# A change to a kernel

A Trainium2 kernel in raw Bass for eight cores. Each change is traced through the code before it is run; then its result is given, and at the end why.

## The inputs

From the reference program:

~~~python
D_MODEL = 1024
BATCH = 1
SEQ = 512
DEPTH = 1
DEC_BATCH = 1
DEC_SEQ = 32
PAST_LEN = 512
CHUNK = 64
EPS = 1e-6
GLA_HEADS = 4
GLA_DK = 128
GLA_DV = 256
GLA_RANK = 16
GLA_TAU = 16.0
SWA_HEADS = 16
SWA_KV_HEADS = 2
SWA_HD = 64
SWA_GROUP = SWA_HEADS // SWA_KV_HEADS
WINDOW = 128
WIN_CHUNKS = WINDOW // CHUNK
D_FF = 2816
GLA_QK_W = GLA_HEADS * GLA_DK
GLA_V_W = GLA_HEADS * GLA_DV
SWA_Q_W = SWA_HEADS * SWA_HD
SWA_KV_W = SWA_KV_HEADS * SWA_HD
SPLITS = (GLA_QK_W, GLA_QK_W, GLA_V_W, GLA_V_W, GLA_RANK,
          SWA_Q_W, SWA_KV_W, SWA_KV_W, D_MODEL, D_MODEL)
IN_W = sum(SPLITS)
kernel_name = "hybrid_gla_swa_macaron_stream_step"
_drawn_inputs = setup_inputs
def setup_inputs(seed: int = 0) -> dict:
    key = jax.random.key(seed)
    ks = jax.random.split(key, 24)
    f32 = jnp.float32
    def nrm(k, shape, scale):
        return jax.random.normal(k, shape, f32) * scale
    L = DEPTH
    return {
        "x_prompt": nrm(ks[0], (BATCH, SEQ, D_MODEL), 1.0),
        "x_sample": nrm(ks[1], (DEC_BATCH, DEC_SEQ, D_MODEL), 1.0),
        "state_gla": nrm(ks[2], (L, DEC_BATCH, GLA_HEADS, GLA_DK, GLA_DV), 1.0),
        "cache_swa_k": nrm(ks[3], (L, DEC_BATCH, WINDOW, SWA_KV_HEADS, SWA_HD), 1.0),
        "cache_swa_v": nrm(ks[4], (L, DEC_BATCH, WINDOW, SWA_KV_HEADS, SWA_HD), 1.0),
        "norm_ffn1": 1.0 + nrm(ks[5], (L, D_MODEL), 0.02),
        "w_ffn1_in": nrm(ks[6], (L, D_MODEL, 2 * D_FF), D_MODEL ** -0.5),
        "w_ffn1_out": nrm(ks[7], (L, D_FF, D_MODEL), D_FF ** -0.5),
        "norm_mix": 1.0 + nrm(ks[8], (L, D_MODEL), 0.02),
        "w_in": nrm(ks[9], (L, D_MODEL, IN_W), D_MODEL ** -0.5),
        "w_gla_gate_up": nrm(ks[10], (L, GLA_RANK, GLA_QK_W), GLA_RANK ** -0.5),
        "b_gla_gate": nrm(ks[11], (L, GLA_QK_W), 0.1),
        "gla_norm": 1.0 + nrm(ks[12], (L, GLA_DV), 0.02),
        "swa_sinks": nrm(ks[13], (L, SWA_HEADS), 0.5),
        "w_branch_gla": nrm(ks[14], (L, GLA_V_W, D_MODEL), GLA_V_W ** -0.5),
        "w_branch_swa": nrm(ks[15], (L, SWA_Q_W, D_MODEL), SWA_Q_W ** -0.5),
        "w_out": nrm(ks[16], (L, D_MODEL, D_MODEL), D_MODEL ** -0.5),
        "norm_ffn2": 1.0 + nrm(ks[17], (L, D_MODEL), 0.02),
        "w_ffn2_in": nrm(ks[18], (L, D_MODEL, 2 * D_FF), D_MODEL ** -0.5),
        "w_ffn2_out": nrm(ks[19], (L, D_FF, D_MODEL), D_FF ** -0.5),
        "norm_final": 1.0 + nrm(ks[20], (D_MODEL,), 0.02),
    }
def setup_inputs(seed=0):
    import zlib
    import numpy as np
    out = dict(_drawn_inputs(seed))
    spreads = {}
    factors = {'norm_ffn1': 4.602,
     'gla_norm': 53.244,
     'swa_sinks': 200.0,
     'norm_ffn2': 20.745,
     'norm_final': 25.809,
     'w_branch_swa': 20.127}
    for name, (base, spread) in spreads.items():
        noise = np.random.default_rng([zlib.crc32(name.encode()), seed]).standard_normal(out[name].shape)
        drawn = base * np.exp(spread * noise) if base else spread * noise
        out[name] = __import__('jax').numpy.asarray(drawn.astype(out[name].dtype))
    for name, factor in factors.items():
        out[name] = (out[name] * factor).astype(out[name].dtype)
    return out
~~~

## The kernel

This version passes the check below. Parts that the changes do not touch are left out, as marked.

~~~python
from contextlib import ExitStack
import concourse.bass as bass
from concourse import mybir
import numpy as np
ALU = mybir.AluOpType
ACT = mybir.ActivationFunctionType
F32 = mybir.dt.float32
F32R = mybir.dt.float32r
AX_X = mybir.AxisListType.X
NCORES = 8
P = 128
D = 1024
KD = D // P
NP, NS = 512, 32
T = NP
OWN = NP // NCORES
PRE = T - OWN
NO = OWN + NS
DFF = 2816
KF = DFF // P
EPS = 1e-6
GH, GDK, GDV, GRANK = 4, 128, 256, 16
GTAU = 16.0
SH, SKV, SHD, WIN = 16, 2, 64, 128
SG = SH // SKV
KEYS_O, KEYS_S = WIN + OWN, WIN + NS
# ... lines 27 to 31 left out
C_GQ, C_GK, C_GV, C_GR, C_GLR = 0, 512, 1024, 2048, 3072
C_SQ, C_SK, C_SV, C_GA, C_GB = 3088, 4112, 4240, 4368, 5392
# ... lines 34 to 36 left out
K_LM = 2 * P
# ... lines 38 to 45 stand in the diff
NSTEP = STEPS_O + STEPS_S
NG = G_SINK + 2 * NSTEP
FO_SPLIT = ((0, 8), (8, 7), (15, 7))
UC = KD * P
BC = 512
KT_UNIT = UC // BC
NB = D // BC
HB = BC // 2
NF2 = DFF // HB
def mixing_order():
    o = []
    def u(*names_and_steps):
        o.extend(("u", n) if isinstance(n, str) else n for n in names_and_steps)
    u("GLR0", ("RS", 0), "SK0", "SV0", ("XI", 0))
    u("GK0", ("XI", 1), ("VK", 0), ("LG", 0), "SQ0.0", ("SP", 0), "SQ0.1", "SQ0.2")
    u("GK1", ("LA", 0), ("LG", 1), "SQ0.3", ("DE", 0), ("SP", 1), "SQ1.0", "SQ1.1", ("QT", 0), ("KD", 0))
# ... lines 62 to 74 stand in the diff
    u("GV5", ("VT", 4), "GB1.3", "GA0.0", ("TH", 1), "GA0.1")
# ... lines 76 to 82 left out
MIX_ORDER = mixing_order()
# ... lines 84 to 90 stand in the diff
def program_order():
    steps, unit, block = [], 0, 0
    def add(kind, name, n_units=0):
# ... lines 94 to 113 left out
    for kind, name in MIX_ORDER:
# ... lines 115 to 136 left out
STEPS, N_UNITS = program_order()
NATIVE_PARTS = {"BS": (1, 3), "BG": (1, 3), "WO": (1, 3), "F2I": (3,)}
NATIVE = {units[0] for kind, name, units, b in STEPS if kind in NATIVE_PARTS and name[1] in NATIVE_PARTS[kind]}
SPLIT_RANK = [sum(v not in NATIVE for v in range(u + 1)) for u in range(N_UNITS)]
PARTED = {kind for kind, name, units, b in STEPS if kind not in ("F1I",) and isinstance(name, tuple)}
PARTS = {kind: 1 + max(name[1] for k, name, _, _ in STEPS if k == kind) for kind in PARTED}
# ... lines 143 to 150 left out
U_MIX = 2 * KF + len(FO_SPLIT) * KD
# ... lines 152 to 158 left out
    bank, before, last, count = [], [], {}, [0, 0]
# ... lines 160 to 165 left out
        last[i] = b
    return bank, before
BANK, BEFORE = bank_order()
RAW, RAW_GROWN = 4, (2, 3, 2)
WPARTS, WPARTS_LATE = 4, 2
AHEAD, AHEAD_LATE, AHEAD_DVE = 3, 5, 3
def slots(grow, none=()):
    found, last, turns, free, size = [], {}, {}, [], 0
# ... lines 174 to 184 left out
        last[s] = u
    return found
U_GROW = UNITS_OF["GB", 1][2], UNITS_OF["GA", 0][2], UNITS_OF["BG", 0][0]
FREED_BY = (("AV", NSTEP - 1), ("LV", GH - 1), ("PS", GH - 1))
U_LATE = UNITS_OF["BS", 0][0]
RAW_SLOT = slots({0: RAW, **dict(zip(U_GROW, RAW_GROWN))})
PART_SLOT = slots({0: WPARTS, U_LATE: WPARTS_LATE}, NATIVE)
def low_on_pool(u):
    full = u < U_MIX or (u < U_F2I and "." not in MIX_UNITS[u - U_MIX])
    return full or (u < U_LATE and u % 2 == 0)
# ... lines 195 to 203 left out
    return found
# ... lines 205 to 213 stand in the diff
        class Region:
            def __init__(self, start, size):
                self.at, self.end = start, start + size
            def place(self, name, shape, dt=F32):
                size = (int(np.prod(shape[1:])) * 4 + 31) // 32 * 32
                assert self.at + size <= self.end, (name, self.at + size - self.end)
                t = nc.alloc_sbuf_tensor_at(name, shape, dt, offset=self.at)
                self.at += size
                return t
        start = (nc.sbuf_base + 63) // 64 * 64
        whole = Region(start, nc.sbuf_usable_end - start)
        raw = [whole.place(f"raw{s}", [P, UC]) for s in range(RAW)]
        wH = [whole.place(f"wH{s}", [P, UC], F32R) for s in range(WPARTS)]
        wL = [whole.place(f"wL{s}", [P, UC], F32R) for s in range(WPARTS)]
        tab = whole.place("tab", [P, NK])
        vec = whole.place("vec", [P, NG])
        rstd = whole.place("rstd", [P, T])
        sqsum = whole.place("sqsum", [P, T])
# ... lines 232 to 248 stand in the diff
        hH = whole.place("hH", [P, KD, T], F32R)
        hL = whole.place("hL", [P, KD, T], F32R)
# ... lines 251 to 258 left out
        GO = r.at
# ... lines 260 to 265 left out
        LATE1 = r.at
# ... lines 267 to 274 stand in the diff
        cvc = r.place("cvc", [P, P])
# ... lines 276 to 279 left out
        probs = r.place("probs", [P, 2, SKV, KEYS_O])
        pts = r.place("pts", [P, 2, SKV, 2, P])
        qg = r.place("qg", [P, GH, NO])
        kg = r.place("kg", [P, GH, NO])
        bo = r.place("bo", [P, GH, NO])
# ... lines 285 to 300 stand in the diff
        LEV = r.at
# ... lines 302 to 309 stand in the diff
        r = Region(H, HSIZE)
# ... lines 311 to 322 left out
        hid2 = Region(HID2, HID + HIDSIZE - HID2).place("hid2", [P, KF, 2, NO], F32R)
# ... lines 324 to 330 stand in the diff
        mx, rden = small[:, 26:28], small[:, 28:30]
        nmax, esum, den, negsink = (small[:, 30 + 2 * NSTEP * i:30 + 2 * NSTEP * (i + 1)] for i in range(4))
# ... lines 333 to 335 left out
        s_const = sem("s_const")
# ... lines 337 to 339 left out
        s_wH = sem("s_wH")
        s_low_pool = sem("s_low_pool")
        s_low_dve = sem("s_low_dve")
        s_unit = sem("s_unit")
        s_att = sem("s_att")
# ... lines 345 to 349 left out
        s_h = sem("s_h")
# ... lines 351 to 358 left out
        s_tanh = sem("s_tanh")
# ... lines 360 to 365 stand in the diff
        s_kde = sem("s_kde")
# ... lines 367 to 370 left out
        s_A = sem("s_A")
        s_srs = sem("s_srs")
        s_obn = sem("s_obn")
# ... lines 374 to 379 stand in the diff
        s_y = sem("s_y")
        s_out = sem("s_out")
        def parted(u):
            return (s_low_pool if low_on_pool(u) else s_low_dve), LOW_RANK[u]
# ... lines 384 to 386 left out
        def parts(u):
            return wH[PART_SLOT[u][0]], wL[PART_SLOT[u][0]]
        def emptied(kind, name, blocks=1):
            return s_free, BLOCK_OF[kind, name] + blocks
        attention = [(kind, name) for kind, name, units, _ in STEPS if not units and kind not in NO_BLOCK]
        def filled(kind, name):
            if (kind, name) in UNITS_OF:
                return s_unit, UNITS_OF[kind, name][-1] + 1
            return s_att, attention.index((kind, name)) + 1
# ... lines 396 to 402 stand in the diff
            return OWN if f == OWN // 2 else NO
        def attention_shape(s):
            return (KEYS_O, OWN) if s < STEPS_O else (KEYS_S, NS)
        block = ctx.enter_context(nc.Block())
        @block.sync
        def _(sp):
            def load(u):
                s, prev, _ = RAW_SLOT[u]
                n = unit_cols(u)
                if u < 2 * KF:
                    src = w_f1i[u]
                elif u < U_MIX:
                    k, part = divmod(u - 2 * KF, len(FO_SPLIT))
# ... lines 416 to 422 stand in the diff
                    sp.wait_ge(s_unit, prev + 1)
                elif prev is not None:
                    sp.wait_ge(*parted(prev))
                elif s >= RAW:
                    grown = [i for i in range(len(RAW_GROWN)) if s >= RAW + sum(RAW_GROWN[:i])][-1]
# ... lines 428 to 430 left out
            for i in range(KD // 2):
                if i < 2:
                    load(i)
                sp.dma_start(xT[:, 2 * i:2 * i + 2, :], x_in[:, 2 * i:2 * i + 2, :]).then_inc(s_x[i], 16)
            for u in range(2, N_UNITS):
                load(u)
# ... lines 437 to 447 stand in the diff
                    pool.tensor_tensor(low[:, 0:n], raw[RAW_SLOT[u][0]][:, 0:n], high[:, 0:n].bitcast(F32),
                                       ALU.subtract).then_inc(s_low_pool, 1)
        @block.tensor
        def _(pe):
            def mm(out, lhsT, rhs, start=True, stop=True):
                return pe.matmul(out, lhsT, rhs, start=start, stop=stop, skip_group_check=True)
            def bank_free(b):
                if BEFORE[b] is not None:
                    pe.wait_ge(s_free, BEFORE[b] + 1)
                return banks[BANK[b]]
# ... lines 458 to 462 left out
            def full_block(b, units, xH, xL, split=((0, KD),), ready=None):
                out = bank_free(b)
                last = split[-1][0] + split[-1][1]
                for u, (k0, n) in zip(units, split):
                    pe.wait_ge(*parted(u))
                    for k in range(k0, k0 + n):
                        if ready is not None:
                            pe.wait_ge(ready[0], ready[1] + k + 1)
                        m = three(out[:, :], u, k - k0, xH[:, k], xL[:, k], k == 0, k == last - 1)
                    m.then_inc(s_unit, 1)
# ... lines 473 to 504 left out
            def norm(n):
                pe.wait_ge(s_acc, (KD - 1) * (n + 1))
                if n:
                    pe.wait_ge(s_rstd, n)
                mm(norm_bank[:, :], ones, sqsum[:, :]).then_inc(s_nrm, 1)
# ... lines 510 to 526 left out
            for kind, name, units, b in STEPS:
# ... lines 528 to 532 left out
                elif kind == "F1O":
# ... lines 534 to 543 stand in the diff
                    part, last = name[1], name[1] == PARTS[kind] - 1
                    half = min(part * NB // (KD // KT_UNIT), NB - 1)
                    k0 = part * KT_UNIT
                    x, x32, ready = {
# ... lines 548 to 583 left out
                elif kind == "VK":
                    pe.wait_ge(*emptied("SV", 0))
                    out = bank_free(b)
                    for i, (c, n) in enumerate(((0, WIN), (WIN, OWN), (KEYS_O, NS))):
                        m = pe.transpose(out[0:n, i * P:(i + 1) * P], vw[:, c:c + n], ident)
# ... lines 589 to 596 stand in the diff
# ... lines 597 to 599 left out
                    m.then_inc(s_att, 1)
# ... lines 601 to 617 left out
                elif kind == "SC":
# ... lines 619 to 622 left out
                    else:
                        q, k = qs[:, 4 * (name - STEPS_O):4 * (name - STEPS_O) + 4, :], kst_s
                        pe.wait_ge(*emptied("QT", name - STEPS_O))
                    pe.wait_ge(s_kst, 1)
                    mm(bank_free(b)[:, 0:SKV * keys], q.rearrange("p j t -> p (j t)"),
# ... lines 628 to 634 stand in the diff
                            m = pe.transpose(out[0:n, (2 * g + i) * P:(2 * g + i + 1) * P],
                                             probs[:, name % 2, g, i * WIN:i * WIN + n], ident)
                    m.then_inc(s_att, 1)
                elif kind == "AV":
                    keys, rest = attention_shape(name)
                    pe.wait_ge(*emptied("PR", name))
# ... lines 641 to 654 stand in the diff
                    for h in range(GH):
                        m = mm(out[0:NO, h * NO:(h + 1) * NO], kg[:, h], qg[:, h])
                    m.then_inc(s_att, 1)
# ... lines 658 to 669 left out
                elif kind == "OX":
                    pe.wait_ge(s_A, name + 1)
                    pe.wait_ge(*emptied("KT", 0))
                    pe.wait_ge(*emptied("VT", 2 * name + 1, 2))
                    pe.wait_ge(*emptied("PS", name))
# ... lines 675 to 685 stand in the diff
            def link(ins):
                nonlocal links
                links += 1
                ins.then_inc(s_act, 1)
                act.wait_ge(s_act, links)
            def split(u):
                if u in NATIVE:
                    return
                s, prev, _ = PART_SLOT[u]
                n = unit_cols(u)
                act.wait_ge(*arrived(u))
                if prev is not None:
# ... lines 698 to 703 stand in the diff
                    act.wait_ge(s_acc, (KD - 1) * n + k - 2)
                act.activation(sqs[:, k % 2, :] if k else sqsum[:, :], xT[:, k], ACT.Square).then_inc(s_sq, 1)
            def all_rstd(n):
                act.wait_ge(s_nrm, n + 1)
                link(act.activation(rstd[:, :], norm_bank[:, :], ACT.Ln, scale=1.0 / D, bias=eps))
                act.activation(rstd[:, :], rstd[:, :], ACT.Exp, scale=-0.5).then_inc(s_rstd, 1)
# ... lines 710 to 716 stand in the diff
# ... lines 717 to 719 left out
            for kind, name, units, b in STEPS:
# ... lines 721 to 753 left out
# ... lines 754 to 760 stand in the diff
                        act.dma_start(kst_s[rows, g, 0:WIN], cache_kT[rows, :]).then_inc(s_mixin, 16)
                    act.dma_start(gla_row[:, :], rows_gla).then_inc(s_gla_row, 16)
                elif kind == "VK":
                    act.wait_ge(*emptied("SV", 0))
# ... lines 765 to 794 left out
                elif kind == "OQ":
                    act.wait_ge(*emptied("OX", name))
                    link(act.activation(junk[:, 0:GDV], ob[:, name], ACT.Square, accum_out=ssq[0:NO, name:name + 1]))
                elif kind == "GN":
# ... lines 799 to 806 stand in the diff
                    act.wait_ge(*emptied(gate, NB - 1))
                    act.activation(dst[:, :], src[:, :], ACT.Tanh, scale=0.5).then_inc(s_gate, 1)
# ... lines 809 to 811 left out
        def _(dve):
            links = 0
            def link(ins):
                nonlocal links
                links += 1
                ins.then_inc(s_dve, 1)
                dve.wait_ge(s_dve, links)
            def empty(ins, b):
                ins.then_inc(s_free, 1)
                dve.wait_ge(s_free, b + 1)
            def copy(dst, src):
                return dve.tensor_scalar(dst, src, 1.0, None, ALU.mult)
# ... lines 824 to 858 left out
            def gather(dst, src, last=None):
# ... lines 860 to 865 stand in the diff
# ... lines 866 to 869 left out
            for kind, name, units, b in STEPS:
# ... lines 871 to 883 left out
                if kind == "NM":
                    if name == 0:
                        dve.wait_ge(s_rstd, 1)
                    elif name == 1:
# ... lines 888 to 895 left out
                        link(normed(slice(OWN, NO), slice(S0, W0)))
# ... lines 897 to 904 stand in the diff
                        dve.tensor_tensor(xsum, xsq[:, 0:1], xsq[:, 1:2], ALU.add).then_inc(s_xsum, 1)
# ... lines 906 to 959 left out
# ... lines 960 to 972 stand in the diff
                            m = copy(kst_s[rows, g, WIN:KEYS_S], kT[rows, KEYS_O:NWIN])
# ... lines 974 to 1031 left out
                elif kind == "VT":
# ... lines 1033 to 1035 left out
                                    out[:, 0:(NT - 1) * P].rearrange("p (t d) -> p t d", d=P))
# ... lines 1037 to 1043 stand in the diff
                    kept = smax[:, name % 2, 0:SKV * keys].rearrange("p (g k) -> p g k", g=SKV)
# ... lines 1045 to 1052 left out
                    link(dve.tensor_reduce(mx, kept, AX_X, ALU.max))
# ... lines 1054 to 1078 stand in the diff
                    for i, f in enumerate(LEVELS):
# ... lines 1080 to 1089 left out
                elif kind == "GX":
                    dve.wait_ge(s_ge, 1)
                    for i, f in enumerate(LEVELS):
                        n = level_tokens(f)
# ... lines 1094 to 1111 stand in the diff
                    dve.tensor_tensor(alev[0:NO, 0, 0:first], out[0:NO, 0:first], tab[0:NO, K_LM:K_LM + first],
# ... lines 1113 to 1117 left out
                    for i, f in enumerate(LEVELS):
                        n = level_tokens(f)
                        late = A[0:NO, name, 0:n].rearrange("p (a t f) -> p a t f", t=2, f=f)[:, :, 1, :]
                        m = dve.tensor_tensor(late, late,
                                              alev[0:NO, i, 0:n // 2].rearrange("p (a f) -> p a f", f=f), ALU.add)
# ... lines 1123 to 1135 stand in the diff
                    link(dve.scalar_tensor_tensor(out=ob[:, :, :], in0=ob[:, :, :], scalar=0.5,
# ... lines 1137 to 1149 left out
def core_table(core):
# ... lines 1151 to 1156 left out
        c[:, K_LM + w * i:K_LM + w * (i + 1)] = (s // (2 * f) == np.arange(w)[None, :] // f) & (s % (2 * f) < f)
# ... lines 1158 to 1165 stand in the diff
def tiles(w):
# ... lines 1167 to 1182 stand in the diff
            q, part = int(name[2]), int(name[4])
            units.append(block_units(own[kind][:, q * BC:(q + 1) * BC])[part])
    return np.stack(units)
def ffn1_units(w_in, w_out):
    first = np.stack([tiles(w_in[:, c0 + j * P:c0 + (j + 1) * P]).reshape(P, UC)
                      for j in range(KF) for c0 in (0, DFF)])
    return first, np.stack([tiles(w_out[:, k * P:(k + 1) * P]).reshape(P, KF * P) for k in range(KD)])
def ffn2_units(w_in, w_out):
    units = []
    first = [block_units(np.concatenate([w_in[:, c0 + j * HB:c0 + (j + 1) * HB] for c0 in (0, DFF)], axis=1))
             for j in range(NF2)]
# ... lines 1194 to 1197 left out
def vector_columns(norm_ffn1, norm_mix, norm_ffn2, b_gate, sinks):
    cols = [v.reshape(-1, P).T for v in (norm_ffn1, norm_mix, norm_ffn2, b_gate)]
    heads = sinks.reshape(SKV, SG)
    for s in range(NSTEP):
# ... lines 1202 to 1208 stand in the diff
    import concourse.bacc as bacc
# ... lines 1210 to 1215 left out
         w_ffn2_out, norm_final))
# ... lines 1217 to 1226 stand in the diff
    shared = {n: np.ascontiguousarray(v) for n, v in shared.items()}
    maps = []
    for core in range(NCORES):
# ... lines 1230 to 1232 left out
        x[PRE - core * OWN:T] = x_prompt[0, 0:(core + 1) * OWN]
# ... lines 1234 to 1240 stand in the diff
    res = run_bass_kernel_spmd(nc, maps, core_ids=list(range(NCORES))).results
    def cache(c):
        return np.ascontiguousarray(c.T).reshape(1, 1, WIN, SKV, SHD)
    last = res[NCORES - 1]
    y = [np.asarray(r["out_0"]) for r in res]
# ... lines 1246 to 1251 stand in the diff
~~~

## The check

Each version is built for the chip and then run in the instruction-level simulator with its race detector on. The run must end, and the outputs must be finite and agree with the reference within bounds. A version can fail by a data race, a semaphore race, a deadlock, NaN or inf, wrong values, a read of memory that it has not written, or a refusal by the build. The simulator fills memory that was never written with NaN and refuses most reads of bytes that still belong to an earlier tile. The race detector takes semaphore waits and drains, with what follows from them, as order. Queue order serves between TensorE's matmuls and transposes, except in the row-tile case below; on another engine it does not order a compute instruction's write after an earlier compute instruction's read, whatever the distance. It also counts as data races, when nothing orders them, two engines on one PSUM bank and 32-partition quadrant, reads included; two matmuls from different row tiles of one tiling mode into one bank and quadrant; and two Pool instructions in which different Q7 cores both read or both write the same 16 partitions, the cores being counted from each operand's start partition. A wait on an engine's compute instruction covers its earlier compute instructions. Most reads of SBUF or PSUM bytes last written under another tensor's name are refused, padding included.

## Change 1, to the kernel above

~~~diff
--- before.py
+++ after.py
@@ -38,8 +38,9 @@
 K_WIN = K_LM + NLV * (NO // 2)
 K_RST = K_WIN + KEYS_O
 K_PRE = K_RST + T
-K_OWN, K_SAM, K_EPS, K_1 = K_PRE + 1, K_PRE + 2, K_PRE + 3, K_PRE + 4
-NK = K_PRE + 5
+K_KEEP, K_FIRST, K_EPS, K_1 = K_PRE + 1, K_PRE + 2, K_PRE + 3, K_PRE + 4
+K_ROWS = K_PRE + 5
+NK = K_ROWS + NO
 MASKED = -1e30
 G_FFN1, G_MIX, G_FFN2, G_BG, G_SINK = 0, 8, 16, 24, 28
 STEPS_O, STEPS_S = SG // 2, 2
@@ -62,13 +63,13 @@
     u("GK2", ("LA", 1), ("LG", 2), "SQ1.2", ("DE", 1), ("SP", 2), ("PT", 0), "SQ1.3", "GQ0.0", ("QT", 1), ("KD", 1))
     u("GK3", ("LA", 2), ("LG", 3), "GQ0.1", ("DE", 2), ("SP", 3), ("PT", 1), ("SC", 0), "GQ0.2", ("SC", 1), ("EX", 0),
       "GQ0.3", ("KD", 2))
-    u("GV0", ("PR", 0), ("GT", 0), "GR0.0", ("EX", 1), ("AV", 0), ("LA", 3), ("PT", 2), ("SC", 2), "GR0.1", ("DE", 3),
-      ("PR", 1), ("EX", 2), "GR0.2", ("OT", 0), ("SC", 3), ("KD", 3))
-    u("GV1", ("VT", 0), ("AV", 1), ("PR", 2), "GR0.3", ("EX", 3), ("PT", 3), ("OT", 1), "GR1.0", ("AV", 2), ("GP", 0),
-      ("PR", 3), ("SC", 4), "GR1.1", ("GE", 0), ("OT", 2), ("EX", 4))
-    u("GV2", ("VT", 1), ("AV", 3), ("SC", 5), ("PR", 4), "GR1.2", ("GX", 0), ("OT", 3), ("EX", 5), ("PS", 0), "GR1.3",
-      ("AV", 4), "GB0.0", ("PR", 5))
-    u("GV3", ("VT", 2), ("OT", 4), ("DG", 0), ("KT", 0), "GB0.1", ("AV", 5), ("TH", 0), ("LV", 0), "GB0.2", ("OT", 5), ("LV", 1),
+    u("GV0", ("PN", 0), ("PR", 0), ("GT", 0), "GR0.0", ("EX", 1), ("AV", 0), ("LA", 3), ("PT", 2), ("SC", 2), "GR0.1", ("DE", 3),
+      ("PN", 1), ("PR", 1), ("EX", 2), "GR0.2", ("SC", 3), ("KD", 3))
+    u("GV1", ("VT", 0), ("AV", 1), ("PN", 2), ("PR", 2), "GR0.3", ("EX", 3), ("PT", 3), "GR1.0", ("AV", 2), ("GP", 0),
+      ("PN", 3), ("PR", 3), ("SC", 4), "GR1.1", ("GE", 0), ("EX", 4))
+    u("GV2", ("VT", 1), ("AV", 3), ("SC", 5), ("PN", 4), ("PR", 4), "GR1.2", ("GX", 0), ("EX", 5), ("PS", 0), "GR1.3",
+      ("AV", 4), "GB0.0", ("PN", 5), ("PR", 5))
+    u("GV3", ("VT", 2), ("DG", 0), ("KT", 0), "GB0.1", ("AV", 5), ("TH", 0), ("LV", 0), "GB0.2", ("LV", 1),
       "GB0.3")
     u("GV4", ("VT", 3), ("OX", 0), ("LV", 2), "GB1.0", ("OQ", 0), ("PS", 1), "GB1.1", ("LV", 3), ("OX", 1), "GB1.2",
       ("OQ", 1))
@@ -84,7 +85,7 @@
 MIX_UNITS = [n for kind, n in MIX_ORDER if kind == "u"]
 FULL = ("GLR", "GK", "GV")
 WINDOWED = ("SK", "SV")
-NO_BLOCK = ("RS", "SP", "LA", "DE", "KD", "EX", "GP", "GE", "GX", "OQ", "GN", "TH", "NM", "GO")
+NO_BLOCK = ("PN", "RS", "SP", "LA", "DE", "KD", "EX", "GP", "GE", "GX", "OQ", "GN", "TH", "NM", "GO")
 TWO_BLOCKS = ("VT", "OX")
 F2I_PARTS = ([(j, i) for half in ((0, 1), (2, 3)) for j in range(2) for i in half]
              + [(j, i) for j in range(2, NF2) for i in range(KD // KT_UNIT)])
@@ -205,9 +206,9 @@
 SPLITS_AT = at_step(ahead)
 LOWS_AT = at_step(lambda u: AHEAD_DVE)
 def build(nc, a, outs):
-    (x_in, w_f1i, w_f1o, w_mix, w_f2, table, vectors, gate_up, state_in, cache_kT, cache_vT, cache_v, rows_gla,
+    (x_in, w_f1i, w_f1o, w_mix, w_f2, table, vectors, state_in, cache_kT, cache_vT, cache_v, rows_gla,
          rows_fin) = a
-    o_y, o_state_p, o_state_s, o_kp, o_vp, o_ks, o_vs = outs
+    o_y, o_state, o_kp, o_vp, o_ks, o_vs = outs
     with ExitStack() as ctx:
         def sem(name):
             return ctx.enter_context(nc.semaphore(name))
@@ -232,17 +233,17 @@
         SQS = whole.at
         sqs = whole.place("sqs", [P, 2, T])
         ft = whole.place("ft", [P, T])
+        FS = whole.at
         fs = whole.place("fs", [P, T])
         FP = whole.at
         fp = whole.place("fp", [P, T])
         fg = whole.place("fg", [P, T])
         xt = whole.place("xt", [NO, D])
-        state_o = whole.place("state_o", [P, GH, GDV])
-        state_s = whole.place("state_s", [P, GH, GDV])
+        state = whole.place("state", [P, GH, GDV])
+        gup = whole.place("gup", [3 * 2 * GRANK, GH * GDK], F32R)
         small = whole.place("small", [P, 88])
         A = whole.place("A", [P, GH, NO])
         alev = whole.place("alev", [P, NLV, NO // 2])
-        otok = whole.place("otok", [P, P])
         X, XSIZE = whole.at, KD * T * 4
         xT = whole.place("xT", [P, KD, T])
         H, HSIZE = whole.at, 2 * KD * T * 4
@@ -267,8 +268,7 @@
         kdT = r.place("kdT", [P, GH, NT, P])
         kT = r.place("kT", [P, NWIN])
         vw = r.place("vw", [P, NWIN])
-        GUP = r.at
-        gup = r.place("gup", [GRANK, GH * GDK])
+        kdTo = r.place("kdTo", [P, GH, P])
         kst_o = r.place("kst_o", [P, SKV, KEYS_O])
         kst_s = r.place("kst_s", [P, SKV, KEYS_S])
         vkeys = r.place("vkeys", [P, 3, P])
@@ -285,16 +285,15 @@
         osum = r.place("osum", [P, KD, NO])
         OSHL = r.at
         osHL = r.place("osHL", [P, KD, 2, NO], F32R)
-        kdTs = r.place("kdTs", [P, GH, P])
         gA = r.place("gA", [NO, D])
         gB = r.place("gB", [NO, D])
-        glr, la1, la2 = fs, fp, (ft, fg)
+        la1, la2 = fp, (ft, fg)
         def instead(at, name, shape, dt=F32):
             return nc.alloc_sbuf_tensor_at(name, shape, dt, offset=at)
         ob = instead(OB, "ob", [NO, GH, GDV])
         go = instead(GO, "go", [NO, D])
         tgo = instead(TGO, "tgo", [NO, D])
-        kdTo = instead(GUP, "kdTo", [P, GH, P])
+        glr = instead(FS, "glr", [3 * 2 * GRANK, T], F32R)
         xf = instead(OSHL, "xf", [P, KD, NO])
         raw += [instead(LATE2 + s * UC * 4, f"raw{RAW + s}", [P, UC]) for s in range(RAW_GROWN[0])]
         r = Region(X, XSIZE)
@@ -302,8 +301,7 @@
         lev = r.place("lev", [P, NLV, GH, NO])
         qeb = r.place("qeb", [P, GH, NO])
         kdo = r.place("kdo", [P, GH, NO])
-        qebo = r.place("qebo", [P, GH, NO])
-        qebs = r.place("qebs", [P, GH, NO])
+        qeq = r.place("qeq", [P, GH, NO])
         raw += [instead(X + s * UC * 4, f"raw{RAW + RAW_GROWN[0] + s}", [P, UC]) for s in range(RAW_GROWN[1])]
         mB = Region(X + RAW_GROWN[1] * UC * 4, D * 4).place("mB", [NO, D])
         raw += [instead(LATE1 + s * UC * 4, f"raw{len(raw) + s}", [P, UC]) for s in range(RAW_GROWN[2])]
@@ -324,7 +322,7 @@
         ident, ones = tab[:, K_ID:K_ID + P], tab[:, K_ONE:K_ONE + P]
         eps, one = tab[:, K_EPS:K_EPS + 1], tab[:, K_1:K_1 + 1]
         win_mask = tab[:, K_WIN:K_WIN + KEYS_O]
-        eLo, eLs, ssq, sln, srs = (small[:, 4 * i:4 * i + 4] for i in range(5))
+        eL, ssq, sln, srs = (small[:, 4 * i:4 * i + 4] for i in range(4))
         nb = small[:, 20:24]
         xsq, rs, rs_half, rs_2 = (small[0:NO, c:c + n] for c, n in ((80, 2), (82, 1), (83, 1), (84, 1)))
         xsum = small[0:NO, 85:86]
@@ -360,6 +358,8 @@
         s_hid = sem("s_hid")
         s_hO = sem("s_hO")
         s_mixin = sem("s_mixin")
+        s_gate_low = sem("s_gate_low")
+        s_gate_zero = sem("s_gate_zero")
         s_kst = sem("s_kst")
         s_sp = sem("s_sp")
         s_gb = sem("s_gb")
@@ -374,6 +374,7 @@
         s_gate = sem("s_gate")
         s_nm = sem("s_nm")
         s_pr = sem("s_pr")
+        s_pn = sem("s_pn")
         s_m = sem("s_m")
         s_xt = sem("s_xt")
         s_os = sem("s_os")
@@ -396,7 +397,16 @@
         def unit_cols(u):
             if 2 * KF <= u < U_MIX:
                 return FO_SPLIT[(u - 2 * KF) % len(FO_SPLIT)][1] * P
+            if u == U_MIX:
+                return KD * GRANK + GH * GDK
             return UC
+        def gate_columns(w, u):
+            return w[:, 0:KD * 3 * 2 * GRANK].rearrange("p (k c i r) -> p k c i r", k=KD, c=3, i=2)
+        def gate_raw(u):
+            r = raw[RAW_SLOT[u][0]][:, 0:KD * GRANK].rearrange("p (k r) -> p k r", k=KD)
+            return r.unsqueeze(2).broadcast_to([P, KD, 3, GRANK])
+        def gate_up_raw(u):
+            return raw[RAW_SLOT[u][0]][0:3 * 2 * GRANK, KD * GRANK:KD * GRANK + GH * GDK]
         def halves(x, f, late):
             return x.rearrange("p h (a t f) -> p h a t f", t=2, f=f)[:, :, :, late, :]
         def level_tokens(f):
@@ -416,7 +426,7 @@
                     c0 = FO_SPLIT[part][0] * P
                     src = w_f1o[k][:, c0:c0 + n]
                 elif u < U_F2I:
-                    src = w_mix[u - U_MIX]
+                    src = w_mix[u - U_MIX][:, 0:n]
                 else:
                     src = w_f2[u - U_F2I]
                 if prev in NATIVE:
@@ -437,11 +447,19 @@
             for q in range(NB):
                 sp.wait_ge(s_y, q + 1)
                 sp.dma_start(o_y[:, q * BC:(q + 1) * BC], xt[:, q * BC:(q + 1) * BC]).then_inc(s_out, 16)
-            sp.wait_ge(s_out, 16 * (8 + NB))
+            sp.wait_ge(s_out, 16 * (7 + NB))
         @block.gpsimd
         def _(pool):
             for u in range(N_UNITS):
-                if low_on_pool(u):
+                if u == U_MIX:
+                    gate = gate_columns(parts(u)[0], u)
+                    pool.wait_ge(s_wH, SPLIT_RANK[u])
+                    pool.tensor_tensor(gate[:, :, :, 1], gate_raw(u), gate[:, :, :, 0].bitcast(F32), ALU.subtract
+                                       ).then_inc(s_gate_low, 1)
+                    pool.wait_ge(s_gate_low, 1)
+                    pool.tensor_tensor(gup[:, :], gate_up_raw(u), gup[:, :].bitcast(F32), ALU.subtract
+                                       ).then_inc(s_low_pool, 1)
+                elif low_on_pool(u):
                     n = unit_cols(u)
                     high, low = parts(u)
                     pool.wait_ge(s_wH, SPLIT_RANK[u])
@@ -534,10 +552,19 @@
                     full_block(b, units, hidH, hidL, FO_SPLIT, (s_hid, 0))
                 elif kind == "NM":
                     pass
+                elif kind == "GLR":
+                    out = bank_free(b)
+                    u, rows = units[0], 3 * 2 * GRANK
+                    pe.wait_ge(*parted(u))
+                    pe.wait_ge(s_h, 2 * KD)
+                    for k in range(KD):
+                        gate = parts(u)[0][:, k * rows:(k + 1) * rows]
+                        mm(out[0:rows, :], gate, hH[:, k], start=(k == 0), stop=False)
+                        m = mm(out[0:rows, :], gate, hL[:, k], start=False, stop=(k == KD - 1))
+                    m.then_inc(s_unit, 1)
+                    norm(1)
                 elif kind in FULL:
-                    full_block(b, units, hH, hL, ready=(s_h, KD) if kind == "GLR" else None)
-                    if kind == "GLR":
-                        norm(1)
+                    full_block(b, units, hH, hL)
                 elif kind in WINDOWED:
                     window_block(b, units[0])
                 elif kind in PARTED:
@@ -589,8 +616,7 @@
                     m.then_inc(s_att, 1)
                 elif kind == "LG":
                     pe.wait_ge(*emptied("GLR", 0))
-                    pe.wait_ge(s_mixin, 16 * 4)
-                    mm(bank_free(b)[:, :], gup[:, name * P:(name + 1) * P], glr[0:GRANK, :]).then_inc(s_att, 1)
+                    mm(bank_free(b)[:, :], gup[:, name * P:(name + 1) * P], glr[:, :]).then_inc(s_att, 1)
                 elif kind == "PT":
                     pe.wait_ge(s_kd, name + 1)
                     out = bank_free(b)
@@ -628,7 +654,7 @@
                        k[:, :, :].rearrange("p g k -> p (g k)")).then_inc(s_att, 1)
                 elif kind == "PR":
                     keys, rest = attention_shape(name)
-                    pe.wait_ge(s_pr, name + 1)
+                    pe.wait_ge(s_pn, name + 1)
                     out = bank_free(b)
                     for g in range(SKV):
                         for i, n in enumerate((WIN, rest)):
@@ -641,14 +667,10 @@
                     pe.wait_ge(*emptied("VK", 0))
                     v = (vkeys[:, 0], vkeys[:, 1]) if name < STEPS_O else (cvc, vkeys[:, 2])
                     out = bank_free(b)
-                    for g in range(SKV):
-                        for i, n in enumerate((WIN, rest)):
-                            m = mm(out[:, g * SHD:(g + 1) * SHD], pts[0:n, name % 2, g, i, :],
-                                   v[i][0:n, g * SHD:(g + 1) * SHD], start=(i == 0), stop=(i == 1))
+                    turned = out[:, 0:SKV * P].rearrange("p (g q) -> p g q", g=SKV)
+                    for i, n in enumerate((WIN, rest)):
+                        m = mm(turned, v[i][0:n, :], pts[0:n, name % 2, :, i, :], start=(i == 0), stop=(i == 1))
                     m.then_inc(s_att, 1)
-                elif kind == "OT":
-                    pe.wait_ge(*emptied("AV", name))
-                    pe.transpose(bank_free(b)[:, 0:P], otok[:, :], ident).then_inc(s_att, 1)
                 elif kind == "DG":
                     pe.wait_ge(s_gx, 1)
                     out = bank_free(b)
@@ -675,11 +697,9 @@
                     v = gvo[0:NO, name * GDV:(name + 1) * GDV]
                     out = bank_free(b)
                     mm(out[0:NO, 0:GDV], A[0:NO, name, :], v, stop=False)
-                    mm(out[0:NO, 0:GDV], qebo[:, name], state_o[:, name], start=False, stop=False)
-                    mm(out[0:NO, 0:GDV], qebs[:, name], state_s[:, name], start=False)
+                    mm(out[0:NO, 0:GDV], qeq[:, name], state[:, name], start=False)
                     out = bank_free(b + 1)
-                    mm(out[:, 0:GDV], kdTo[0:NO, name], v)
-                    mm(out[:, GDV:2 * GDV], kdTs[0:NO, name], v).then_inc(s_att, 1)
+                    mm(out[:, 0:GDV], kdTo[0:NO, name], v).then_inc(s_att, 1)
         @block.scalar
         def _(act):
             links = 0
@@ -698,6 +718,12 @@
                     act.wait_ge(s_unit, prev + 1)
                 elif s >= WPARTS:
                     act.wait_ge(s_unit, U_LAST_FULL + 1)
+                if u == U_MIX:
+                    act.activation(gate_columns(wH[s], u)[:, :, :, 0], gate_raw(u), ACT.Copy)
+                    rows = slice(2 * 2 * GRANK, 3 * 2 * GRANK)
+                    act.wait_ge(s_gate_zero, 1)
+                    act.activation(gup[rows, :], gate_up_raw(u)[rows], ACT.Copy).then_inc(s_wH, 1)
+                    return
                 act.activation(wH[s][:, 0:n], raw[RAW_SLOT[u][0]][:, 0:n], ACT.Copy).then_inc(s_wH, 1)
             def square(n, k):
                 if k >= 3:
@@ -710,7 +736,7 @@
             split(0)
             split(1)
             act.dma_start(tab[:, :], table).then_inc(s_const, 16)
-            act.dma_start(state_s[:, :, :], state_in).then_inc(s_const, 16)
+            act.dma_start(state[:, :, :], state_in).then_inc(s_const, 16)
             for k in range(KD):
                 act.wait_ge(s_x[k // 2], 16)
                 square(0, k)
@@ -754,7 +780,6 @@
                 elif kind == "RS":
                     all_rstd(1)
                     act.wait_ge(s_unit, U_MIX)
-                    act.dma_start(gup[:, :], gate_up).then_inc(s_mixin, 16)
                     act.dma_start(cvc[:, :], cache_v).then_inc(s_mixin, 16)
                     for g in range(SKV):
                         rows = slice(g * SHD, (g + 1) * SHD)
@@ -799,8 +824,7 @@
                     link(act.activation(sln[0:NO], ssq[0:NO], ACT.Ln, scale=1.0 / GDV, bias=eps[0:NO]))
                     act.activation(srs[0:NO], sln[0:NO], ACT.Exp, scale=-0.5).then_inc(s_srs, 1)
                     act.wait_ge(*emptied("OX", GH - 1, 2))
-                    act.dma_start(o_state_p, state_o[:, :, :]).then_inc(s_out, 16)
-                    act.dma_start(o_state_s, state_s[:, :, :]).then_inc(s_out, 16)
+                    act.dma_start(o_state, state[:, :, :]).then_inc(s_out, 16)
                     act.dma_start(fin_row[:, :], rows_fin).then_inc(s_fin_row, 16)
                 elif kind == "TH":
                     gate, src, dst = (("GR", go, tgo), ("GB", gB, gB), ("GA", gA, gA))[name]
@@ -860,6 +884,7 @@
                 dve.tensor_copy(dst[:, 0:OWN], src[:, PRE:T])
                 return dve.tensor_copy(dst[:, OWN:NO], src[:, S0:W0])
             dve.wait_ge(s_vec, 16)
+            dve.memset(gup[:, :].bitcast(F32), 0.0).then_inc(s_gate_zero, 1)
             for k in range(KD):
                 dve.wait_ge(s_x[k // 2], 16)
                 split_in(k, G_FFN1)
@@ -897,8 +922,6 @@
                         link(dve.tensor_tensor(osum[:, :, :], osum[:, :, :], vec[:, G_MIX:G_MIX + KD].unsqueeze(2)
                                                .broadcast_to([P, KD, NO]), ALU.mult))
                         all_parts(hO, s_hO)
-                        dve.memset(qebo[:, :, OWN:NO], 0.0)
-                        dve.memset(qebs[:, :, 0:OWN], 0.0)
                         link(dve.memset(lev[:, 0, :, OWN:NO], MASKED))
                     else:
                         dve.wait_ge(s_xsq, NB * (name - 1))
@@ -960,13 +983,17 @@
                 elif kind == "MT":
                     turned_halves(mHL, m32, name, out, b)
                 elif kind == "GLR":
-                    empty(dve.tensor_tensor(glr[0:GRANK, :], out[0:GRANK, :], rstd[0:GRANK, :], ALU.mult), b)
+                    n = 3 * 2 * GRANK
+                    rows = slice(2 * GRANK, 2 * 2 * GRANK)
+                    link(dve.tensor_tensor(la2[1][0:n, :], out[0:n, :], rstd[0:n, :], ALU.mult))
+                    link(copy(glr[:, :], la2[1][0:n, :]))
+                    empty(dve.tensor_tensor(glr[rows, :], la2[1][rows, :], glr[rows, :].bitcast(F32), ALU.subtract), b)
                 elif kind in WINDOWED:
                     dst = kT if kind == "SK" else vw
                     dve.tensor_tensor(dst[:, 0:KEYS_O], out[:, W0:T], rstd[:, W0:T], ALU.mult)
                     empty(dve.tensor_tensor(dst[:, KEYS_O:NWIN], out[:, S0:W0], rstd[:, S0:W0], ALU.mult), b)
                     if kind == "SK":
-                        dve.wait_ge(s_mixin, 16 * 4)
+                        dve.wait_ge(s_mixin, 16 * 3)
                         for g in range(SKV):
                             rows = slice(g * SHD, (g + 1) * SHD)
                             copy(kst_o[rows, g, :], kT[rows, 0:KEYS_O])
@@ -1037,7 +1064,9 @@
                     empty(dve.tensor_copy(gv[0:n, name // 2 % 2, NT - 1, c], out[0:n, (NT - 1) * P:NT * P]), b)
                     empty(dve.tensor_copy(gvo[0:NO, name * P:(name + 1) * P], banks[BANK[b + 1]][0:NO, 0:P]), b + 1)
                 elif kind == "PS":
-                    empty(dve.tensor_copy(state_o[:, name], out[:, 0:GDV]), b)
+                    empty(dve.scalar_tensor_tensor(out=state[:, name], in0=state[:, name],
+                                                   scalar=tab[:, K_FIRST:K_FIRST + 1], in1=out[:, 0:GDV],
+                                                   op0=ALU.mult, op1=ALU.add), b)
                 elif kind == "SC":
                     keys, _ = attention_shape(name)
                     scores = out[:, 0:SKV * keys].rearrange("p (g k) -> p g k", g=SKV)
@@ -1054,25 +1083,30 @@
                     link(dve.scalar_tensor_tensor(out=nmax[:, c], in0=mx, scalar=-SHD ** -0.5, in1=negsink[:, c],
                                                   op0=ALU.mult, op1=ALU.min))
                     dve.tensor_tensor(esum[:, c], sink[:, c], nmax[:, c], ALU.add).then_inc(s_nm, 1)
+                elif kind == "PN":
+                    keys, _ = attention_shape(name)
+                    c = slice(2 * name, 2 * name + 2)
+                    dve.wait_ge(s_pr, name + 1)
+                    link(dve.tensor_tensor(rden, den[:, c], esum[:, c], ALU.add))
+                    link(dve.reciprocal(rden, rden))
+                    kept = probs[:, name % 2, :, 0:keys]
+                    dve.tensor_tensor(kept, kept, rden.unsqueeze(2).broadcast_to([P, SKV, keys]), ALU.mult
+                                      ).then_inc(s_pn, 1)
+                    dve.wait_ge(s_pn, name + 1)
                 elif kind == "PR":
                     _, n = attention_shape(name)
                     turned = out[:, :].rearrange("p (g i q) -> p g i q", g=SKV, i=2)
                     dve.tensor_copy(pts[:, name % 2, :, 0, :], turned[:, :, 0, :])
                     empty(dve.tensor_copy(pts[0:n, name % 2, :, 1, :], turned[0:n, :, 1, :]), b)
                 elif kind == "AV":
-                    c = slice(2 * name, 2 * name + 2)
-                    link(dve.tensor_tensor(rden, den[:, c], esum[:, c], ALU.add))
-                    link(dve.reciprocal(rden, rden))
-                    empty(dve.tensor_tensor(otok[:, :].rearrange("p (g d) -> p g d", g=SKV),
-                                            out[:, 0:P].rearrange("p (g d) -> p g d", g=SKV),
-                                            rden.unsqueeze(2).broadcast_to([P, SKV, SHD]), ALU.mult), b)
-                elif kind == "OT":
                     if name < STEPS_O:
                         dst, t = osum[:, 2 * name:2 * name + 2, 0:OWN], OWN
                     else:
                         s = name - STEPS_O
                         dst, t = osum[:, 4 * s:4 * s + 4, OWN:NO], NS
-                    empty(copy(dst, out[:, 0:P].rearrange("p (j t) -> p j t", t=t)), b)
+                    turned = out[:, 0:SKV * P].rearrange("p (g j t) -> p g j t", g=SKV, t=t)
+                    copy(dst[0:SHD], turned[0:SHD, 0])
+                    empty(copy(dst[SHD:P], turned[SHD:P, 1]), b)
                     if name == NSTEP - 1:
                         all_parts(osHL, s_os)
                 elif kind == "GP":
@@ -1094,18 +1128,17 @@
                         x = lev[:, i, :, 0:n]
                         dve.tensor_tensor(halves(x, f, 0), halves(x, f, 0), halves(kg[:, :, 0:n], f, 0), ALU.mult)
                         dve.tensor_tensor(halves(x, f, 1), halves(x, f, 1), halves(qg[:, :, 0:n], f, 1), ALU.mult)
-                    dve.tensor_copy(eLo.unsqueeze(2), qeb[:, :, OWN - 1:OWN])
-                    dve.tensor_copy(eLs.unsqueeze(2), qeb[:, :, NO - 1:NO])
-                    dve.tensor_tensor(qebo[:, :, 0:OWN], qeb[:, :, 0:OWN], qg[:, :, 0:OWN], ALU.mult)
-                    dve.tensor_tensor(qebs[:, :, OWN:NO], qeb[:, :, OWN:NO], qg[:, :, OWN:NO], ALU.mult)
+                    link(dve.tensor_tensor(qeb[:, :, :], qeb[:, :, :], tab[:, K_ROWS:K_ROWS + NO].unsqueeze(1)
+                                           .broadcast_to([P, GH, NO]), ALU.mult))
+                    dve.tensor_tensor(eL.unsqueeze(2), qeb[:, :, OWN - 1:OWN], qeb[:, :, NO - 1:NO], ALU.add)
+                    dve.tensor_tensor(qeq[:, :, :], qeb[:, :, :], qg[:, :, :], ALU.mult)
                     dve.tensor_tensor(kdo[:, :, :], kdo[:, :, :], kg[:, :, :], ALU.mult).then_inc(s_gx, 1)
                 elif kind == "DG":
                     empty(dve.tensor_tensor(A[0:NO], out[0:NO, 0:GH * NO].rearrange("p (h t) -> p h t", h=GH),
                                             ident[0:NO, 0:NO].unsqueeze(1).broadcast_to([NO, GH, NO]), ALU.mult), b)
                 elif kind == "KT":
                     turned = out[0:NO, :].rearrange("p (h d) -> p h d", h=GH)
-                    dve.tensor_scalar(kdTo[0:NO], turned, tab[0:NO, K_OWN:K_OWN + 1], None, ALU.mult)
-                    empty(dve.tensor_scalar(kdTs[0:NO], turned, tab[0:NO, K_SAM:K_SAM + 1], None, ALU.mult), b)
+                    empty(dve.tensor_scalar(kdTo[0:NO], turned, tab[0:NO, K_KEEP:K_KEEP + 1], None, ALU.mult), b)
                 elif kind == "LV":
                     w = NO // 2
                     first = OWN // 2
@@ -1123,13 +1156,12 @@
                         if i + 1 < NLV:
                             link(m)
                     m.then_inc(s_A, 1)
+                    dve.wait_ge(s_A, name + 1)
                 elif kind == "OX":
                     empty(dve.tensor_copy(ob[:, name], out[0:NO, 0:GDV]), b)
                     grown = banks[BANK[b + 1]]
-                    dve.scalar_tensor_tensor(out=state_o[:, name], in0=state_o[:, name], scalar=eLo[:, name:name + 1],
-                                             in1=grown[:, 0:GDV], op0=ALU.mult, op1=ALU.add)
-                    empty(dve.scalar_tensor_tensor(out=state_s[:, name], in0=state_s[:, name],
-                                                   scalar=eLs[:, name:name + 1], in1=grown[:, GDV:2 * GDV],
+                    empty(dve.scalar_tensor_tensor(out=state[:, name], in0=state[:, name],
+                                                   scalar=eL[:, name:name + 1], in1=grown[:, 0:GDV],
                                                    op0=ALU.mult, op1=ALU.add), b + 1)
                 elif kind == "GN":
                     dve.wait_ge(s_srs, 1)
@@ -1158,8 +1190,10 @@
     c[:, K_WIN:K_WIN + KEYS_O] = np.where(np.arange(KEYS_O) < WIN - core * OWN, MASKED, 0.0)[None, :]
     c[:, K_RST:K_RST + T] = ((np.arange(T) % PRE != 0) & ((core > 0) | (np.arange(T) > S0)))[None, :]
     c[:, K_PRE] = SAMPLE_TILE * P + s[:, 0] >= PRE - core * OWN
-    c[:, K_OWN] = s[:, 0] < OWN
-    c[:, K_SAM] = s[:, 0] >= OWN
+    kept = (np.arange(P) >= OWN) == (core == 0)
+    c[:, K_KEEP] = kept
+    c[:, K_FIRST] = core == 0
+    c[:, K_ROWS:K_ROWS + NO] = kept[None, 0:NO]
     c[:, K_EPS] = EPS
     c[:, K_1] = 1.0
     return c
@@ -1167,16 +1201,21 @@
     return w.reshape(-1, P, w.shape[1]).transpose(1, 0, 2)
 def block_units(w):
     return list(tiles(w).reshape(P, -1, UC).transpose(1, 0, 2))
-def mixing_units(w_in, w_bgla, w_bswa, w_out):
+def mixing_units(w_in, w_bgla, w_bswa, w_out, gate_up):
     heads = w_bswa.reshape(SKV, SG, SHD, D).transpose(1, 0, 2, 3).reshape(SH * SHD, D)
     queries = w_in[:, C_SQ:C_SK].reshape(D, SKV, SG, SHD).transpose(0, 2, 1, 3).reshape(D, SH * SHD)
-    first = {"GK": C_GK, "GV": C_GV, "SK": C_SK, "SV": C_SV, "GL": C_GLR}
+    first = {"GK": C_GK, "GV": C_GV, "SK": C_SK, "SV": C_SV}
+    gate = np.zeros((P, UC), w_in.dtype)
+    gate[:, 0:KD * GRANK] = tiles(w_in[:, C_GLR:C_GLR + GRANK]).reshape(P, KD * GRANK)
+    gate[0:3 * 2 * GRANK, KD * GRANK:KD * GRANK + GH * GDK] = np.tile(gate_up, (3 * 2, 1))
     own = {"GQ": w_in[:, C_GQ:C_GK], "SQ": queries, "GR": w_in[:, C_GR:C_GLR], "GA": w_in[:, C_GA:C_GB],
            "GB": w_in[:, C_GB:], "BS": heads, "BG": w_bgla, "WO": w_out}
     units = []
     for name in MIX_UNITS:
         kind = name[:2]
-        if kind in first:
+        if kind == "GL":
+            units.append(gate)
+        elif kind in first:
             c = first[kind] + int(name[-1]) * P
             units.append(tiles(w_in[:, c:c + P]).reshape(P, UC))
         else:
@@ -1202,7 +1241,7 @@
         j = np.repeat(np.arange(2) + 2 * s, OWN) if s < STEPS_O else np.repeat(np.arange(4) + 4 * (s - STEPS_O), NS)
         cols.append(heads[:, j].T)
     return np.concatenate(cols, axis=1)
-_OUTS = [(NO, D), (P, GH, GDV), (P, GH, GDV), (P, WIN), (P, WIN), (P, WIN), (P, WIN)]
+_OUTS = [(NO, D), (P, GH, GDV), (P, WIN), (P, WIN), (P, WIN), (P, WIN)]
 def kernel(x_prompt, x_sample, state_gla, cache_swa_k, cache_swa_v, norm_ffn1, w_ffn1_in, w_ffn1_out, norm_mix, w_in,
            w_gla_gate_up, b_gla_gate, gla_norm, swa_sinks, w_branch_gla, w_branch_swa, w_out, norm_ffn2, w_ffn2_in,
            w_ffn2_out, norm_final):
@@ -1217,10 +1256,11 @@
     f1i, f1o = ffn1_units(w_ffn1_in[0], w_ffn1_out[0])
     ck, cv = (c[0, 0].reshape(WIN, SKV * SHD) for c in (cache_swa_k, cache_swa_v))
     shared = {
-        "f1i": f1i, "f1o": f1o, "mix": mixing_units(w_in[0], w_branch_gla[0], w_branch_swa[0], w_out[0]),
+        "f1i": f1i, "f1o": f1o, "mix": mixing_units(w_in[0], w_branch_gla[0], w_branch_swa[0],
+                                                                      w_out[0], w_gla_gate_up[0]),
         "f2": ffn2_units(w_ffn2_in[0], w_ffn2_out[0]),
         "vectors": vector_columns(norm_ffn1[0], norm_mix[0], norm_ffn2[0], b_gla_gate[0], swa_sinks[0]),
-        "gate_up": w_gla_gate_up[0], "state": state_gla[0, 0].transpose(1, 0, 2),
+        "state": state_gla[0, 0].transpose(1, 0, 2),
         "ck_t": ck.T, "cv_t": cv.T, "cv": cv,
         "rows_gla": np.repeat(gla_norm, NO, axis=0), "rows_fin": np.repeat(norm_final[None], NO, axis=0),
     }
@@ -1234,7 +1274,7 @@
         maps.append({"x": np.ascontiguousarray(tiles(x.T)), "table": core_table(core), **shared})
     nc = bacc.Bacc("TRN2", target_bir_lowering=False, num_devices=NCORES, dynamic_dma_scratch_size=1024)
     args = [nc.dram_tensor(n, maps[0][n].shape, mybir.dt.from_np(maps[0][n].dtype), kind="ExternalInput").ap()
-            for n in ("x", "f1i", "f1o", "mix", "f2", "table", "vectors", "gate_up", "state", "ck_t", "cv_t", "cv",
+            for n in ("x", "f1i", "f1o", "mix", "f2", "table", "vectors", "state", "ck_t", "cv_t", "cv",
                       "rows_gla", "rows_fin")]
     outs = [nc.dram_tensor(f"out_{i}", shape, F32, kind="ExternalOutput").ap() for i, shape in enumerate(_OUTS)]
     build(nc, args, outs)
@@ -1246,6 +1286,6 @@
     y_prompt = np.concatenate([v[0:OWN] for v in y])[None]
     y_sample = np.ascontiguousarray(y[0][OWN:NO])[None]
     return (y_prompt, y_sample, np.ascontiguousarray(last["out_1"].transpose(1, 0, 2))[None, None],
-            cache(last["out_3"]), cache(last["out_4"]),
-            np.ascontiguousarray(res[0]["out_2"].transpose(1, 0, 2))[None, None],
-            cache(res[0]["out_5"]), cache(res[0]["out_6"]))
+            cache(last["out_2"]), cache(last["out_3"]),
+            np.ascontiguousarray(res[0]["out_1"].transpose(1, 0, 2))[None, None],
+            cache(res[0]["out_4"]), cache(res[0]["out_5"]))
~~~

### Trace

1. Hunks in order.
 - Table: `K_KEEP, K_FIRST` replace `K_OWN, K_SAM`; `K_ROWS` adds NO = 96 columns.
 - Order: `("PN", i)` enters before each `("PR", i)`, all `OT` leave; `PN` joins `NO_BLOCK`.
 - Arguments: `gate_up` and one state output leave.
 - SBUF: one `state` for two; `gup` becomes [96, 512] F32R in `whole`; `otok`, `kdTs` leave; `kdTo` takes the old `gup` place; `glr` becomes [96, 512] F32R at `FS`; `qeq` replaces `qebo`, `qebs`; `eL` replaces `eLo`, `eLs`.
 - Semaphores: `s_gate_low`, `s_gate_zero`, `s_pn`; `s_out` total 8 to 7; `s_mixin` 4 to 3.
 - Unit U_MIX: 640 columns, with own code on ACT, Pool, PE and DVE.
 - PE: `GLR`, `LG`, `PR`, `AV`, `OX`. DVE: `memset`, `GLR`, `PN`, `AV`, `PS`, `GX`, `KT`, `LV`, `OX`.
 - Host: table, unit packing, outputs.

2. Load of U_MIX. `unit_cols` gives 8·16 + 512 = 640, and `src = w_mix[u - U_MIX][:, 0:n]` takes the same count. The host puts the gate in columns 0:128 and `np.tile(gate_up, (6, 1))`, 96 rows, in 128:640; `gate_up_raw` reads rows 0:96, columns 128:640. The packing agrees.

3. High half on ACT. `gate_columns` views columns 0:768 of `wH` as (k, c, i, r) = (8, 3, 2, 16). ACT writes i = 0 from a raw view broadcast over c: three free dims each side. Then it writes `gup` rows 64:96 and increments `s_wH` once, as any split unit does. The wait on `s_gate_zero` is met by the DVE memset ahead of its loop, which depends only on `s_vec`.

4. Low half on Pool. `low_on_pool(U_MIX)`: "GLR0" has no ".", so it is true, and `parted` names `s_low_pool`. Pool waits `s_wH`, writes i = 1, waits `s_gate_low` ≥ 1, then writes all of `gup` as raw minus `gup`, with one `s_low_pool`. Rows 0:64 held zero, so they become rounded gate_up; rows 64:96 become the low part. Are the zeros ordered before Pool? DVE to ACT by `s_gate_zero`, ACT to Pool by `s_wH`. Every operand starts at partition 0, so each Q7 core stays on its own partitions. No PSUM operand is involved. Could SP refill raw early? `parted(prev)` is reached by Pool's last raw read, and the ACT reads precede it.

5. Reuse of `wH` by Pool. Pool normally writes `wL`. The next user of the slot waits `s_unit, prev + 1`, and PE gives that after waiting on Pool. The former user was waited for by ACT before its first write. Ordered.

6. `GLR` on PE. It waits `parted(u)` and `s_h` 16, the same final value as KD + 7 + 1 before. For k = 0, 3, 7 the weights are columns 0:96, 288:384, 672:768, contiguous in the layout of step 3. M = 96, N = 512: one bank. First start at k = 0, last stop at k = 7 with `hL`. One `s_unit`, then `norm(1)` as before.

7. `GLR` on DVE. `fg[0:96] = out * rstd`, linked; `glr` = rounded copy, linked; `glr[32:64] = fg - glr`. All start partitions match within each instruction. Rows against `gup`: 0:32 high×high, 32:64 low×high, 64:96 high×low; the 16-row halves carry the high and low gate products, both multiplied by gate_up. The sum is the three-product form. Is `glr` read under the name `fs`? The copy writes all 96×512 under `glr` before the subtraction and before `LG`. Does a later writer of `fg` meet the third read? `empty` follows that read, DVE waits on it, and `LG` waits `emptied("GLR", 0)`.

8. `LG`. The contraction is 96 rows on both operands. `gup` was complete before PE passed `parted(U_MIX)`, so dropping the `s_mixin` wait there loses nothing for `gup`. `cvc` is another matter: PE reads it in `AV` for steps 4 and 5. DVE waits `s_mixin` 48 in `SK` before the copies behind `s_kst`, and `SC` on PE waits `s_kst`. Three DMAs remain (one `cvc`, two `kst_s`), so 48 is reachable and full.

9. `PN`. DVE waits `s_pr, name + 1`, forms `rden` with two links, scales `probs[:, name % 2, :, 0:keys]` and waits on `s_pn`. Trips: PN 0 after EX 0; PN 2 after EX 2; PN 5 after EX 5. Each ACT step stands earlier in the order, so no cycle appears; PE `PR` waits `s_pn`, also set earlier. Are `den` and `esum` finished at `s_pr`? The EX lines are left out; the printed old chain to their DVE reader in `AV` was PE's `s_pr` wait, then `PR`, then `AV`, so the same semaphore carried it. A later EX overwriting the buffer already had to follow `PR`'s reads, and `PN` precedes those. `rden` rewrites follow the `s_pn` wait.

10. `AV`. lhsT `v[i][0:n, :]` is n×128; rhs `pts[0:n, s, :, i, :]` is n×2×128; output 128×256 fp32, half a bank. Row h·64 + d needs g = h: DVE copies `turned[0:64, 0]` and `turned[64:128, 1]`, start partitions 0→0 and 64→64. Shapes are (64, 2, 64) for steps 0–3 and (64, 4, 32) for 4–5, matching `dst`. `empty` on the second covers the first, and `all_parts` runs after that wait. `pts` slot: PR 2 follows AV 0 and AV 1; PR 5 follows AV 3 and AV 4. Ordered.

11. Space in X. With six levels (32 to 1, inferred from OWN = 64 and halving), `lev` is 6·4·96·4 = 9216, `qeb` and `kdo` 1536 each: 12288, so `qeq` lies at 12288–13824, beyond the three grown raw slots and under `mB`, as `qebo` did. `qeq` is read in `OX`, after LV; the slots freed by LV 3 do not reach it. `kdTo` is 2048 B, equal to the old `gup` place. `whole` loses 4608 B and gains 2048 + 384.

12. `GX`. `qeb` is masked in place and linked; `eL` sums two columns of which one is zeroed; `qeq` covers all 96 columns, so the removed memsets are not missed. `s_gx` rides on the last instruction and PE waits on it in `DG`. DVE's own later read of `eL` comes after several `s_free` waits.

13. One state. Core 0 keeps rows ≥ 64 (sample); others keep rows < 64. `PS`: state·K_FIRST + prefix. On core 0 the prefix is zero-padded x, and `K_PRE` needs a position ≥ 448, which no row of one 128-row tile holding the sample before the window reaches; the prefix sum is therefore taken as zero, `SAMPLE_TILE` itself being left out. Prompt rows on core 0 start from a zero state, so their missing `qeq` term is zero. On other cores state·0 is finite. PE waits `emptied("PS", name)` before reading `state`, and DVE updates it after the `OX` matmuls. The host takes `out_1` of the last core as prompt state and of core 0 as sample state, and sample y from core 0. These agree.

14. The load of `state` shares `s_const` with `tab`. DVE's wait for it is left out; DVE's first read of `state` is now `PS`, long after PE and DVE use `tab`. The two transfers share one semaphore, and per the Trainium skill's DMA page only a full count proves landing; no printed line shows a partial wait.

15. Counts. One output DMA fewer: 7 + NB. `o_state` leaves after `emptied("OX", GH - 1, 2)`. In `LV`, the wait `s_A, name + 1` follows the instruction that increments it.

16. No fault is found. The riskiest new access is Pool's in-place write of `gup`, read by PE in `LG`; it closes by `pe.wait_ge(*parted(u))` in `GLR` with `s_low_pool` on that write. The residual risk lies in unprinted lines: EX, the `s_const` waits, and any other user of `fs` or `fg`. The forecast is a pass.

Verdict before the run: it passes the check (chance of passing: 82 in 100).

### Result

The version passed the check. It also gave the right result on a Trainium2 chip.

## Why change 1 passed

A near version failed with a data race:

~~~text
RaceCondition: Serialization hazard (Pool instruction with Q7 core 4 reading SBUF partitions 64-79 then Pool instruction with Q7 core 0 reading SBUF partitions 64-79): the earlier instruction is Pool instruction #74 and engine Pool is only synchronized with Pool instructions through #73 when the current instruction issues; two Q7 cores both reading, or both writing, the same 16 SBUF partitions at the same time can corrupt data and hang the Pool engine (seen on trn2 hardware). Make the Pool engine wait for the earlier instruction's completion before it issues the current one.
Earlier instruction:
[cut]
~~~

From that version to this one (the hunks that bear on the fault; 4 others are left out):

~~~diff
--- before.py
+++ after.py
@@ -360,4 +359,6 @@
         s_hO = sem("s_hO")
         s_mixin = sem("s_mixin")
+        s_gate_low = sem("s_gate_low")
+        s_gate_zero = sem("s_gate_zero")
         s_kst = sem("s_kst")
         s_sp = sem("s_sp")
@@ -453,8 +454,9 @@
                 if u == U_MIX:
                     gate = gate_columns(parts(u)[0], u)
-                    rows = slice(2 * 2 * GRANK, 3 * 2 * GRANK)
                     pool.wait_ge(s_wH, SPLIT_RANK[u])
-                    pool.tensor_tensor(gate[:, :, :, 1], gate_raw(u), gate[:, :, :, 0].bitcast(F32), ALU.subtract)
-                    pool.tensor_tensor(gup[rows, :], gate_up_raw(u)[rows], gup[rows, :].bitcast(F32), ALU.subtract
+                    pool.tensor_tensor(gate[:, :, :, 1], gate_raw(u), gate[:, :, :, 0].bitcast(F32), ALU.subtract
+                                       ).then_inc(s_gate_low, 1)
+                    pool.wait_ge(s_gate_low, 1)
+                    pool.tensor_tensor(gup[:, :], gate_up_raw(u), gup[:, :].bitcast(F32), ALU.subtract
                                        ).then_inc(s_low_pool, 1)
                 elif low_on_pool(u):
@@ -718,7 +720,8 @@
                     act.wait_ge(s_unit, U_LAST_FULL + 1)
                 if u == U_MIX:
-                    act.wait_ge(s_unit, U_MIX)
                     act.activation(gate_columns(wH[s], u)[:, :, :, 0], gate_raw(u), ACT.Copy)
-                    act.activation(gup[:, :], gate_up_raw(u), ACT.Copy).then_inc(s_wH, 1)
+                    rows = slice(2 * 2 * GRANK, 3 * 2 * GRANK)
+                    act.wait_ge(s_gate_zero, 1)
+                    act.activation(gup[rows, :], gate_up_raw(u)[rows], ACT.Copy).then_inc(s_wH, 1)
                     return
                 act.activation(wH[s][:, 0:n], raw[RAW_SLOT[u][0]][:, 0:n], ACT.Copy).then_inc(s_wH, 1)
@@ -882,4 +885,5 @@
                 return dve.tensor_copy(dst[:, OWN:NO], src[:, S0:W0])
             dve.wait_ge(s_vec, 16)
+            dve.memset(gup[:, :].bitcast(F32), 0.0).then_inc(s_gate_zero, 1)
             for k in range(KD):
                 dve.wait_ge(s_x[k // 2], 16)
~~~

The near version broke at Pool's pair of subtractions for unit `U_MIX`. The rule, from the message and the checker's terms, is that Q7 cores are counted from each operand's start partition. Two Pool instructions in which different cores read, or write, the same 16 partitions need a wait between them.

In the near version the first subtraction covered 128 partitions from 0, so core 4 read 64-79. The second used `gup[rows, :]` and `gate_up_raw(u)[rows]` with rows 64:96, so core 0 read 64-79. That is the message's pair: every other printed Pool operand starts at partition 0, so only the second subtraction has core 0 reading 64-79. In the near version `act.wait_ge(s_unit, U_MIX)`, passed on to Pool by `s_wH`, orders the subtractions of the earlier units, so #74, the first one not waited for, is the first subtraction of this pair. Nothing stood between them.

The passing version removes it twice. `gup[:, :]` and `gate_up_raw(u)` start at partition 0, so core 4 reads 64-79 in both instructions. `pool.wait_ge(s_gate_low, 1)` also orders them, met by the first's `.then_inc(s_gate_low, 1)`. Either one alone is not run.

Subtracting over all 96 rows needs known contents in rows 0:64. The DVE `memset` writes zeros, `act.wait_ge(s_gate_zero, 1)` orders ACT after it, and `s_wH` orders Pool after ACT. Rows 0:64 thus become raw minus zero, and rows 64:96 raw minus the rounded copy.

The trace in hindsight. Step 4 decided the case: it noted the wait on `s_gate_low`, the partition-0 start of every Pool operand, and the memset → ACT → Pool chain through `s_gate_zero` and `s_wH`. Step 16 names the `gup` write as riskiest but closes it by the PE wait, whereas the near version broke between Pool's two subtractions, which step 4 had closed.

Steps 9 and 14 rested on left-out EX and `s_const` lines, step 11 on inferred `LEVELS`, step 13 on an unseen `SAMPLE_TILE`. The pass settles for the simulator the doubts about `fs`, `fg` and `state`. The correct result on the chip shows one good run and does not separately test each order.

To carry over. When a Pool instruction is added on a slice that starts above partition 0, count its Q7 cores from that start and compare with the neighbouring Pool instructions on the same partitions. Where the cores differ, look for a completion wait between the two.
